# A change to a kernel

A Trainium2 kernel in raw Bass. Each change is traced through the code before it is run; then its result is given, and at the end why.

## The inputs

From the reference program:

~~~python
D_MODEL = 2048
BATCH = 1
SEQ = 256
DEPTH = 1
N_META = 16
CHUNK = 64
HG_CHUNK = 16
LEAD_PAD = CHUNK - N_META
EPS = 1e-6
NEG = -1e30
LB_FLOOR = 1e-30
HG_HEADS = 4
HG_KDIM = 128
HG_VDIM = 128
HG_KEY = HG_HEADS * HG_KDIM
HG_WIDTH = HG_HEADS * HG_VDIM
ML_HEADS = 4
ML_QK = 64
ML_V = 128
ML_QK_W = ML_HEADS * ML_QK
ML_WIDTH = ML_HEADS * ML_V
GATE_CAP = 15.0
SSM_HEADS = 16
SSM_HEADDIM = 64
SSM_WIDTH = SSM_HEADS * SSM_HEADDIM
SSM_STATE = 128
SSM_GROUPS = 4
SSM_BC = SSM_GROUPS * SSM_STATE
CONV_W = 4
CONV_CH = SSM_WIDTH + 2 * SSM_BC
D_MIX = HG_WIDTH + ML_WIDTH + SSM_WIDTH
IN_SPLITS = (HG_KEY, HG_KEY, HG_WIDTH, HG_WIDTH,
             ML_QK_W, ML_QK_W, ML_WIDTH, ML_WIDTH, ML_HEADS, ML_HEADS,
             SSM_WIDTH, CONV_CH, SSM_HEADS)
D_IN = sum(IN_SPLITS)
N_GROUPS_MOE = 4
EXPERTS_PER_GROUP = 8
N_EXPERTS = N_GROUPS_MOE * EXPERTS_PER_GROUP
TOP_K = 2
D_EXPERT = 512
MOE_BLOCK = 128
kernel_name = 'hymba_hgrn2_mlstm_ssd_hmoe'
~~~

The reference program's inputs, by name, type and shape:

~~~text
x: float32 [1, 256, 2048]
meta_tokens: float32 [16, 2048]
hg_lb_logits: float32 [1, 512]
norm_mix_w: float32 [1, 2048]
w_in: float32 [1, 2048, 6680]
hg_norm_w: float32 [1, 512]
ml_b_i: float32 [1, 4]
ml_b_f: float32 [1, 4]
ml_norm_w: float32 [1, 512]
ssm_conv_w: float32 [1, 4, 2048]
ssm_conv_b: float32 [1, 2048]
ssm_dt_bias: float32 [1, 16]
ssm_a_log: float32 [1, 16]
ssm_d: float32 [1, 16]
ssm_norm_w: float32 [1, 1024]
w_out: float32 [1, 2048, 2048]
norm_ffn_w: float32 [1, 2048]
moe_w_group: float32 [1, 2048, 4]
moe_b_group: float32 [1, 4]
moe_w_router: float32 [1, 4, 2048, 8]
moe_b_router: float32 [1, 4, 8]
moe_w1: float32 [1, 32, 2048, 512]
moe_w3: float32 [1, 32, 2048, 512]
moe_w2: float32 [1, 32, 512, 2048]
final_norm_w: float32 [2048]
~~~

## The kernel

This version passes the check below. Parts that the changes do not touch are left out, as marked.

~~~python
import numpy as np
import concourse.bass as bass
from concourse import mybir
from contextlib import ExitStack
class Steps:
    def __init__(self, eng, sem):
        self.eng, self.sem, self.n, self.reg, self.per = eng, sem, 0, None, 0
    def link(self, ins):
        ins.then_inc(self.sem, 1)
        self.n += 1
        self.eng.wait_ge(self.sem, self.n if self.reg is None else self.reg * self.per + self.n)
    def enter(self, reg, per):
        self.reg, self.per, self.before = reg, per, self.n
# ... lines 14 to 17 left out
def hymba_moe_layer(nc, x, meta_tokens, hg_lb_logits, norm_mix_w, w_in, hg_norm_w, ml_b_i, ml_b_f,
# ... lines 19 to 27 left out
    P = 128
    D = x.shape[2]
    NM = meta_tokens.shape[0]
    SEQ = x.shape[1]
    T = NM + SEQ
    KD = D // P
# ... lines 34 to 40 left out
    GRP, EPG = moe_w_router.shape[1], moe_w_router.shape[3]
    NE = GRP * EPG
    FE = moe_w1.shape[3]
    KF = FE // P
    NA = SEQ // P
    CAP = 32
    QR = P // CAP
    NB = SEQ // CAP
    NOV = (2 * SEQ) // (CAP + 1)
    NFB = (NB - 1) * NE
# ... lines 51 to 57 left out
    HQ, HF, HV, HG_, MQ, MK, MV, MO = 24, 28, 32, 36, 40, 42, 44, 48
# ... lines 59 to 67 left out
    PM, PF, PH_, PL, PS, PW, PB = 0, 16, 32, 36, 40, 48, 112
# ... lines 69 to 71 left out
    PW_ = WS0 + WS1 + WD
    ctx = ExitStack()
    with ctx:
        def sb(name, shape, dt=f32):
            return ctx.enter_context(nc.sbuf_tensor(name, shape, dt))
        def sem(name):
            return ctx.enter_context(nc.semaphore(name))
        RING = NSLOT * SLOT
# ... lines 80 to 82 left out
        hT = big[:, RING + KD * T:RING + 2 * KD * T].rearrange("p (k t) -> p k t", t=T)
# ... lines 84 to 90 left out
        MC = P // NM
# ... lines 92 to 124 left out
        ident = sb("ident", [P, P])
        ones = sb("ones", [P, T])
        before = sb("before", [P, P])
        mcaus = sb("mcaus", [P, PW_])
        LV = [1, 2, 4, 8, 16, 32, 64]
        mlev = sb("mlev", [P, len(LV), P])
        par_rows = CBr[:, 0:P]
        lb_rows = CBr[:, P:2 * P]
        epsc = sb("epsc", [P, 1])
        fss = sb("fss", [P, NA, 4])
        frs = sb("frs", [P, NA])
        par = sb("par", [P, P + 4])
# ... lines 137 to 144 stand in the diff
        ss3 = sb("ss3", [P, NA + 1])
        dg = EPb[:, 0:NA * P].rearrange("p (a c) -> p a c", a=NA)
        dgm = EPb[:, NA * P:NA * P + NM]
        sel16 = EPb[:, NA * P + NM:NA * P + 2 * NM]
        gpart = EPb[:, 3 * P:3 * P + T]
        Rb = sb("Rb", [P, T])
        gX = sb("gX", [NFD, T])
        gA = hv[0:NFD, 0, 0:T]
        gZ = sb("gZ", [NFD, T])
        gQ = hv[0:NFD, 1, 0:T]
        gL = hv[0:MLH, 2, 0:T]
        gG = sb("gG", [MLH, T])
        colc = sb("colc", [P, NT, 2 * NFD + MLH])
        pb = [ctx.enter_context(nc.psum_tensor(f"bank{i}", [P, 512], f32)) for i in range(8)]
# ... lines 159 to 161 left out
        E_AT = (2 * SLOT, 4 * SLOT, 0, RING + KD * T)
        def eslot(j):
            return big[:, E_AT[j]:E_AT[j] + ESLOT]
        def part(lo, n):
            return pflat[:, lo:lo + n]
        assert E_AT[3] + ESLOT - RING - 2 * KD * T == 3840
        h2 = big[:, RING:RING + NA * D].rearrange("p (a d) -> p a d", a=NA)
        u2 = part(3840, NA * D).rearrange("p (a d) -> p a d", a=NA)
        xs = part(7936, 512)
        xsT = part(8448, 512).rearrange("p (j g s) -> p j g s", j=4, g=QR)
        hs1 = part(8960, 512)
        ssb = part(9472, KF * CAP)
# ... lines 174 to 180 stand in the diff
        wT = part(13376, NA * P)
        fout = big[:, E_AT[0]:E_AT[0] + NA * D].rearrange("p (a d) -> p a d", a=NA)
        fsq = big[:, E_AT[1]:E_AT[1] + NA * D].rearrange("p (a d) -> p a d", a=NA)
        rat = [9792, 10816]
        def ro(n):
            rat[0] += n
            assert rat[0] <= rat[1]
            return pflat[:, rat[0] - n:rat[0]]
        RK = sb("RK", [P, NA, NE])
        WE = sb("WE", [P, NA, NE])
        io_r = sb("io_r", [P, NB * CAP])
        io_e = sb("io_e", [P, NE])
        io_c = sb("io_c", [P, NFB])
# ... lines 194 to 200 stand in the diff
        ov_e = sb("ov_e", [P, NOV], i32)
        ov_b = sb("ov_b", [P, NOV], i32)
        ov_n = sb("ov_n", [P, 1], i32)
# ... lines 204 to 206 left out
        LWID = [T if h <= 8 or h == 2 * P else 2 * P for h in LH]
        PAR_DMAS = 10
# ... lines 209 to 215 stand in the diff
            "xv_T xv_ev e_ready e_exp sq_ready sum_ready rs_ready ssm_gated hsig hg_gate hlin hln z_gate "
            "hv_T hv_ev lv_d lv_e ml_e ml_exp ml_o ml_abs ml_h mo_gate hg_done "
            "nw_in wr_ready t_ps t_ev u2_ev ss_sq fw_in oh_ready wo_ready xs_ps xs_ev xT_ps xT_ev "
            "h1_ps h3_ps h1_ev h3_ev hT_ps silu_ev hT_ready wt_ev y_ps ys_ev cb_ps y_acc "
            "f_sq f_g f_rs f_act f_sum f_rms ss_sum rms2 "
# ... lines 221 to 224 left out
        X_IN = [sem(f"tokens_in{a}") for a in range(NA)]
        meta_in = sem("meta_in")
# ... lines 227 to 236 stand in the diff
        ohg = ro(NA * GRP).rearrange("p (a c) -> p a c", a=NA)
# ... lines 238 to 250 stand in the diff
            dve.wait_ge(s["lg_ready"], 1)
            for a in range(NA):
# ... lines 253 to 271 stand in the diff
                last = V.max(me_[:, a, :], e8[:, a, :])
            step.link(last)
            for a in range(NA):
                V.max_index(ie[:, a, :], me_[:, a, :], e8[:, a, :])
            V.tensor_tensor(rt_ex[:, :, GRP:GRP + 1], me_[:, :, 1:2], me_[:, :, 0:1], ALU.subtract).then_inc(s["gmax"], 1)
            dve.wait_ge(s["gmax"], 1)
            step.link(V.tensor_copy(ief, ie[:, :, 0:2]))
            step.link(V.scalar_tensor_tensor(ief, bc(igf, [P, NA, 2]), float(EPG), ief, ALU.mult, ALU.add))
            for j in range(2):
                last = V.tensor_tensor(OH[:, :, j, :], io_e[:, 0:NE].unsqueeze(1).to_broadcast([P, NA, NE]),
# ... lines 282 to 293 stand in the diff
            step.link(V.reciprocal(w01[:, :, 0:1], wden))
            step.link(V.tensor_tensor(w01[:, :, 1:2], w01[:, :, 0:1], rt_ex[:, :, GRP:GRP + 1], ALU.mult))
# ... lines 296 to 298 left out
            for a in range(NA):
                last = V.scalar_tensor_tensor(WE[:, a, :], OH[:, a, 1, :], w01[:, a, 1:2], WE[:, a, :],
                                              ALU.mult, ALU.add)
            step.link(last)
        AHEAD = 4
        def further_passes(V, step, i0):
            if i0 == 0:
                for b in range(1, NB):
                    last = V.tensor_scalar(F_[:, (b - 1) * NE:b * NE], cnt[:, :], float(CAP * b), None, ALU.is_gt)
# ... lines 308 to 311 left out
            for i in range(i0, NOV, AHEAD):
                step.link(V.scalar_tensor_tensor(S_, O_, float(i), F_, ALU.is_equal, ALU.mult))
                for q, src in enumerate((io_c, io_b)):
                    step.link(V.scalar_tensor_tensor(Sj, S_, 1.0, src[:, :], ALU.mult, ALU.mult,
                                                     accum_out=ovf[:, q, i:i + 1]))
            if i0 == AHEAD - 1:
                V.tensor_copy(ov_e[:, :], ovf[:, 0, :])
                V.tensor_copy(ov_b[:, :], ovf[:, 1, :]).then_inc(s["ov_ready"], 1)
# ... lines 320 to 331 left out
        def _(sp):
# ... lines 333 to 335 left out
            sp.dma_start(wg[:, :, NFD:NFD + MLH],
                         w_in[0, :, C_IF:C_IF + MLH].rearrange("(k p) c -> p k c", p=P)).then_inc(s["gatew_in"], 16)
            sp.dma_start(wg[:, :, 0:MLH],
                         w_in[0, :, C_IF + MLH:C_Z].rearrange("(k p) c -> p k c", p=P)).then_inc(s["gatew_in"], 16)
            sp.dma_start(wg[:, :, MLH:NFD],
                         w_in[0, :, C_DT:C_DT + SSH].rearrange("(k p) c -> p k c", p=P)).then_inc(s["gatew_in"], 16)
            for c in range(1, (NIN + NOUT) // 2):
                if c == 12:
# ... lines 344 to 350 stand in the diff
                w, col = (w_in, COLS[2 * c]) if 2 * c < NIN else (w_out, P * (2 * c - NIN))
                sp.dma_start(wchunk(c % 2), columns(w, col)).then_inc((s["in_a"], s["in_b"])[c % 2], 16)
# ... lines 353 to 361 left out
            sp.wait_ge(s["t_ps"], 4 * NA)
# ... lines 363 to 378 left out
            sp.wait_ge(s["ov_ready"], 1)
            count = sp.value_load(ov_n[0:1, 0:1], min_val=0, max_val=NOV)
# ... lines 381 to 389 left out
            for a, q, done in ((0, 0, s["f_act"]), (0, 1, s["f_act"]), (1, 1, s["f_done"]), (1, 0, s["f_done"])):
                sp.wait_ge(done, 1 + (q if a == 0 else 1 - q))
                sp.dma_start(out[0, a * P:(a + 1) * P, q * 1024:(q + 1) * 1024],
                             fout[:, a, q * 1024:(q + 1) * 1024]).then_inc(s["out_sem"], 16)
            sp.wait_ge(s["out_sem"], 64)
        @block.gpsimd
        def _(pool):
# ... lines 397 to 400 left out
            V.affine_select(out=ident[:, :], in_=ident[:, :], compare_op=ALU.not_equal, fill=1.0, base=0,
                            pattern=[[-1, P]], channel_multiplier=1).then_inc(s["ident_ready"], 1)
# ... lines 403 to 414 left out
            V.tensor_tensor(sel16, selq[:, 0:NM], selq[:, NM:2 * NM], ALU.add).then_inc(s["selq_ready"], 1)
            step.link(V.memset(wg[:, :, NFD + MLH:32], 0.0))
            V.affine_select(out=before[:, :], in_=before[:, :], compare_op=ALU.is_gt, fill=0.0, base=0,
                            pattern=[[1, P]], channel_multiplier=-1)
            for c, n in ((0, P), (WS0, P), (WS0 + WS1, TL)):
                V.affine_select(out=mcaus[:, c:c + n], in_=mcaus[:, c:c + n], compare_op=ALU.is_ge, fill=0.0,
                                base=0, pattern=[[1, n]], channel_multiplier=-1)
            for li, h in enumerate(LV):
                m = mlev[:, li, :].rearrange("p (b r h) -> p b r h", r=2, h=h)[:, :, 1, :]
                step.link(V.memset(m, 1.0))
                step.link(V.affine_select(out=m, in_=m, compare_op=ALU.is_ge, fill=0.0, base=0,
                                          pattern=[[-2 * h, P // (2 * h)], [0, h]], channel_multiplier=1))
# ... lines 427 to 434 stand in the diff
            V.iota(io_b[:, :], pattern=[[CAP, NB - 1], [0, NE]], base=CAP, channel_multiplier=0,
                   allow_small_or_imprecise_dtypes=True).then_inc(s["iotas"], 1)
# ... lines 437 to 441 left out
            def spread_rows(dst, r0, n):
                return pool.dma_start(dst.rearrange("p r t -> p (r t)"),
                                      rows_d[r0:r0 + n, :].rearrange("r t -> (r t)").partition_broadcast(P))
            for p in range(SSH // 2):
                if p >= 3:
                    pool.wait_ge(s["e_ready"], p - 2)
                spread_rows(ssm_rows[p % 3], 2 * p, 2).then_inc(ssm_rows_in[p % 3], 16)
                if p == 2:
# ... lines 450 to 463 stand in the diff
            for j in range(6):
                a, d = j // 4, j % 4
                pool.wait_ge(s["y_acc"], count * 8 + (8 * (NE - 1) + j + 1))
                V.tensor_tensor(fout[:, a, d * 512:(d + 1) * 512], h2[:, a, d * 512:(d + 1) * 512],
                                fw[:, d * 512:(d + 1) * 512], ALU.mult).then_inc(s["f_g"], 1)
        @block.scalar
        def _(act):
# ... lines 471 to 474 left out
            for c in range(MC):
                act.dma_start(xmeta[NM * c:NM * (c + 1), :],
                              meta_tokens[:, c * (D // MC):(c + 1) * (D // MC)]).then_inc(meta_in, 16)
            par_dmas = [(par_rows[PF:PF + 16, :], norm_ffn_w[0].rearrange("(r c) -> r c", c=P)),
# ... lines 479 to 481 left out
                        (par_rows[PW:PW + 64, :], ssm_conv_w[0].rearrange("j (r c) -> (j r) c", c=P)),
                        (par_rows[PB:PB + 16, :], ssm_conv_b[0].rearrange("(r c) -> r c", c=P)),
# ... lines 484 to 490 stand in the diff
            act.wait_ge(s["params_zeroed"], 1)
            V.activation(spare[:, 0:1], epsc[:, :], ACT.Ln)
            def row_squares(a):
                src = xin[:, a, :] if a < NA else xmeta
                act.wait_ge(X_IN[a] if a < NA else meta_in, 16 if a < NA else 16 * MC)
                junk = big[:, RING + a * D:RING + a * D + (D if a < NA else D // MC)]
                V.activation(junk, src, ACT.Square, accum_out=ss3[:, a:a + 1]).then_inc(s["sums_in"], 1)
            def token_rows(i):
                a, g = i // 4, i % 4
                act.wait_ge(s["v_ev"], i + 1)
                V.activation(hT[:, 4 * g:4 * g + 4, NM + a * P:NM + (a + 1) * P],
                             pb[i % 4][:, :].rearrange("p (k t) -> p k t", k=4), ACT.Copy).then_inc(s["x_ev"], 1)
# ... lines 503 to 516 left out
            V.activation(Rb[:, :], Rb[:, :], ACT.Exp, scale=-0.5).then_inc(s["rms_ready"], 1)
            for dst, src in ((gcols[0:MLH, 0:1], ml_b_f), (gcols[MLH:NFD, 0:1], ssm_dt_bias),
                             (gcols[MLH:NFD, 1:2], ssm_a_log), (gcols[0:MLH, 2:3], ml_b_i)):
                act.dma_start(dst, src[0].rearrange("(r c) -> r c", c=1)).then_inc(s["gate_cols_in"], 16)
# ... lines 521 to 528 left out
            V.activation(gpart, pb[5][:, 0:T], ACT.Copy).then_inc(s["gate_sb"], 1)
# ... lines 530 to 532 left out
            V.activation(gL[:, :], pb[6][IG0:IG0 + MLH, 0:T], ACT.Tanh, scale=1.0 / 15, bias=gcols[0:MLH, 2:3]).then_inc(
                s["li_ready"], 1)
            act.wait_ge(s["fd_x"], 1)
            V.activation(gX[0:MLH, :], gX[0:MLH, :], ACT.Tanh, scale=1.0 / 15).then_inc(s["fd_tanh"], 1)
            act.wait_ge(s["fd_x"], 2)
            step.link(V.activation(gQ[:, :], gX[:, :], ACT.Abs))
            V.activation(gQ[:, :], gQ[:, :], ACT.Exp, scale=-1.0).then_inc(s["fd_e"], 1)
            act.wait_ge(s["em_t"], 1)
            V.activation(gZ[0:MLH, :], gZ[0:MLH, :], ACT.Exp, scale=-1.0).then_inc(s["em_exp"], 1)
# ... lines 542 to 548 left out
            def v_out(c):
                a, n = c % 3, TT[c % 3][1]
                act.wait_ge(s["hv_T"], c + 1)
                V.activation((hv, mv)[c // 3][0:n, a, :], pb[(7, 7, 7, 4, 5, 4)[c]][0:n, :],
                             ACT.Copy).then_inc(s["hv_ev"], 1)
            def x_out(m):
                a, part = m // 2, m % 2
                n = TT[a][1]
                act.wait_ge(s["xv_T"], m + 1)
                V.activation(xv[0:n, a, part * 512:(part + 1) * 512], pb[4 + m % 4][0:n, :],
                             ACT.Copy).then_inc(s["xv_ev"], 1)
# ... lines 560 to 564 left out
            def gate_exp(h):
                act.wait_ge(s["ml_e"], h + 1)
                V.activation(E2[:, h % 2, 0:WS0 + WS1], E2[:, h % 2, 0:WS0 + WS1], ACT.Exp, scale=-1.0)
                V.activation(E2[0:TL, h % 2, WS0 + WS1:PW_], E2[0:TL, h % 2, WS0 + WS1:PW_], ACT.Exp,
                             scale=-1.0).then_inc(s["ml_exp"], 1)
# ... lines 570 to 572 left out
            def squares(made, count, src, sq):
                act.wait_ge(made, count)
                V.activation(sq, src, ACT.Square).then_inc(s["sq_ready"], 1)
            def inverse_rms(no, tiles, rs):
                for g in range(4):
                    act.wait_ge(s["sum_ready"], 4 * no + g + 1)
                    last = V.activation(rs[:, g, :], pb[4 + g][:, 0:T], ACT.Ln, scale=1.0 / (P * tiles),
                                        bias=epsc[:, 0:1])
                step.link(last)
                V.activation(rs[:, :, :], rs[:, :, :], ACT.Exp, scale=-0.5).then_inc(s["rs_ready"], 1)
# ... lines 583 to 586 left out
            V.activation(proj[:, HF:HF + 4, :], proj[:, HF:HF + 4, :], ACT.Sigmoid, scale=-1.0).then_inc(s["hsig"], 1)
# ... lines 588 to 628 left out
            for u in range(40, 48):
# ... lines 630 to 640 left out
                if u == 47:
                    act.wait_ge(s["in_ev"], 4 + 48)
                    V.activation(proj[:, Z0 + 4:Z0 + 8, :], proj[:, Z0 + 4:Z0 + 8, :], ACT.Silu).then_inc(s["z_gate"], 1)
# ... lines 644 to 678 stand in the diff
                             pb[2][:, :].rearrange("t (p k) -> t k p", k=KF), ACT.Copy).then_inc(s["h1_ev"], 1)
            def silu(n):
                act.wait_ge(s["hT_ps"], n + 1)
                V.activation(ssb, pb[4][:, 0:KF * CAP], ACT.Silu).then_inc(s["silu_ev"], 1)
            def rows_y(n):
# ... lines 684 to 711 stand in the diff
            rows_y(count + (NE - 1))
            def square(j):
                a, d = j // 4, j % 4
                act.wait_ge(s["y_acc"], count * 8 + (8 * (NE - 1) + j + 1))
                V.activation(fsq[:, a, d * 512:(d + 1) * 512], h2[:, a, d * 512:(d + 1) * 512], ACT.Square,
                             accum_out=fss[:, a, d:d + 1]).then_inc(s["f_sq"], 1)
            def root(a):
                act.wait_ge(s["f_sum"], a + 1)
                V.activation(frs[:, a:a + 1], frs[:, a:a + 1], ACT.Sqrt, scale=1.0 / D, bias=epsc[:, 0:1]).then_inc(
# ... lines 721 to 729 left out
            for q in range(2):
                V.activation(fout[:, 0, q * 1024:(q + 1) * 1024], fout[:, 0, q * 1024:(q + 1) * 1024], ACT.Copy,
                             scale=frs[:, 0:1]).then_inc(s["f_act"], 1)
        @block.vector
        def _(dve):
# ... lines 735 to 739 left out
            V.tensor_copy(par[:, PM:PM + KD], pb[5][:, 0:KD]).then_inc(s["mix_ev"], 1)
# ... lines 741 to 749 left out
            for h in range(2):
                V.tensor_tensor(vT.rearrange("p (c h) t -> p h c t", h=2)[:, h, :, 0:NM],
                                pb[4][:, h * P:(h + 1) * P].rearrange("p (c t) -> p c t", c=MC),
                                par[:, PM:PM + KD].rearrange("p (c h) -> p h c", h=2)[:, h, :].unsqueeze(2).to_broadcast(
                                    [P, MC, NM]), ALU.mult).then_inc(s["v_ev"], 1)
# ... lines 755 to 760 left out
            V.tensor_copy(par[:, KD:P + 4], pb[7][:, KD:P + 4]).then_inc(s["par_ev"], 1)
            dve.wait_ge(s["par_ev"], 1)
            V.tensor_tensor(lb4[:, 0, :], par[:, P:P + 4], par[:, P:P + 4], ALU.subtract).then_inc(s["lb_diff"], 1)
# ... lines 764 to 786 left out
            V.tensor_scalar(gX[:, :], pb[6][0:NFD, 0:T], gcols[:, 0:1], None, ALU.add).then_inc(s["fd_x"], 1)
# ... lines 788 to 845 left out
            def level_scale(l):
                dve.wait_ge(s["lv_e"], l + 1)
                wl, wr_ = halves(W[l % 2], l)
                kl, _ = halves(proj[:, HF:HF + 4, :], l)
                _, qr = halves(proj[:, HQ:HQ + 4, :], l)
# ... lines 851 to 916 left out
            def gate_scores(h):
# ... lines 918 to 927 left out
                V.tensor_tensor(P2[0:TL, h % 2, WS0 + WS1:PW_], P2[0:TL, h % 2, WS0 + WS1:PW_],
                                mcaus[0:TL, WS0 + WS1:PW_], ALU.mult).then_inc(s["ml_pt"], 1)
# ... lines 930 to 1015 left out
            dve.wait_ge(s["in_ev"], 4 + NIN)
            for h in range(MLH):
# ... lines 1018 to 1024 stand in the diff
                V.tensor_tensor(hT[:, u, NM:T], hT[:, u, NM:T], pb[u % 4][:, 0:SEQ], ALU.add).then_inc(s["in_ev"], 1)
            routing(dve, V, step)
            def tokens_hot(n, e, b):
                for a in range(NA):
                    last = V.tensor_scalar(oh[:, a, :], io_r[:, bass.ds(b, CAP)], RK[:, a, bass.ds(e, 1)],
                                           rs2[:, a:a + 1], ALU.is_equal, ALU.mult)
                last.then_inc(s["oh_ready"], 1)
            def weights_hot(n, e, b):
                for a in range(NA):
                    last = V.tensor_scalar(wo[:, a, :].rearrange("p (g s) -> p g s", g=QR),
                                           io_r[:, bass.ds(b, CAP)].unsqueeze(1).to_broadcast([P, QR, CAP]),
# ... lines 1036 to 1041 stand in the diff
                              pb[3][:, :].rearrange("t (p k) -> t k p", k=KF)).then_inc(s["h3_ev"], 1)
            def gated(n):
                dve.wait_ge(s["silu_ev"], n + 1)
                V.tensor_tensor(hTb, ssb, pb[4][:, KF * CAP:2 * KF * CAP], ALU.mult).then_inc(s["hT_ready"], 1)
            def sums(n, first=False, part=range(8), banks=SUM_BANKS):
                if not first and part[0] == 0:
                    dve.wait_ge(s["y_acc"], n * 8)
                for j in part:
                    a, d = j // 4, j % 4
                    dve.wait_ge(s["cb_ps"], n * 8 + (j + 1))
                    V.tensor_tensor(h2[:, a, d * 512:(d + 1) * 512], h2[:, a, d * 512:(d + 1) * 512],
                                    pb[banks[j]][:, :], ALU.add).then_inc(s["y_acc"], 1)
            def spread_out(n):
                V.tensor_copy(wT, pb[4][:, 2 * KF * CAP:2 * KF * CAP + NA * P]).then_inc(s["wt_ev"], 1)
            tokens_hot(0, 0, 0)
            weights(dve, V, step)
# ... lines 1058 to 1077 stand in the diff
            for n in range(1, AHEAD):
                hidden3(n)
# ... lines 1080 to 1085 stand in the diff
                further_passes(V, step, n)
            with dve.Fori(AHEAD, NE - 3) as i:
# ... lines 1088 to 1093 stand in the diff
            hidden3(NE - 2)
            gated(NE - 2)
            sums(NE - 3)
            spread_out(NE - 2)
            dve.wait_ge(s["ov_ready"], 1)
            count = dve.value_load(ov_n[0:1, 0:1], min_val=0, max_val=NOV)
            sums(NE - 2)
            with dve.If(count > 0):
                with dve.Fori(0, count) as i:
                    e = dve.value_load(ov_e[0:1, bass.ds(i, 1)], min_val=0, max_val=NE - 1)
# ... lines 1104 to 1109 stand in the diff
                    sums(i + (NE - 1))
# ... lines 1111 to 1116 stand in the diff
            def mean(a):
                dve.wait_ge(s["f_sq"], 4 * a + 4)
                V.tensor_reduce(frs[:, a:a + 1], fss[:, a, :], AX.X, ALU.add).then_inc(s["f_sum"], 1)
# ... lines 1120 to 1122 left out
            sums(last, part=range(6), banks=LAST_BANKS)
            mean(0)
            sums(last, part=range(6, 8), banks=LAST_BANKS)
# ... lines 1126 to 1129 left out
            dve.wait_ge(s["y_acc"], count * 8 + 8 * NE)
            dve.wait_ge(s["fw_in"], 16)
            V.scalar_tensor_tensor(fout[:, 1, 1024:2048], h2[:, 1, 1024:2048], frs[:, 1:2], fw[:, 1024:2048],
                                   ALU.mult, ALU.mult).then_inc(s["f_done"], 1)
            dve.wait_ge(s["f_g"], 6)
            V.tensor_scalar(fout[:, 1, 0:1024], fout[:, 1, 0:1024], frs[:, 1:2], None, ALU.mult).then_inc(s["f_done"], 1)
        @block.tensor
        def _(pe):
            V = nc.tensor
            def product(outs, pairs, start=True, stop=True):
                n = len(pairs)
                for j, (a, b) in enumerate(pairs):
                    last = V.matmul(outs, a, b, start=start and j == 0, stop=stop and j == n - 1)
                return last
            pe.wait_ge(s["ident_ready"], 1)
            pe.wait_ge(s["mix_in"], 16)
            V.transpose(pb[5][:, 0:KD], par_rows[0:KD, :], ident[0:KD, 0:KD]).then_inc(s["mix_T"], 1)
# ... lines 1147 to 1167 left out
            V.transpose(pb[7][:, P:P + 4], lb_rows[0:4, :], ident[0:4, 0:4]).then_inc(s["par_T"], 1)
            def tile(u):
# ... lines 1170 to 1181 left out
                product(pb[u % 4][:, f:T], [(wchunk(c % 2)[:, k, u % 2 * P:(u % 2 + 1) * P], src[:, k, f:T])
                                            for k in range(KD)]).then_inc(s["in_tile"], 1)
# ... lines 1184 to 1281 left out
            for u in range(3):
                tile(u)
                if u == 1:
                    pe.wait_ge(s["uT_ready"], 1)
                    pe.wait_ge(s["gatew_in"], 48)
# ... lines 1287 to 1371 left out
            def by_rows(k):
                pe.wait_ge(s["in_ev"], 4 + NIN + k + 1)
# ... lines 1374 to 1383 stand in the diff
                if k == KD - 1:
                    last.then_inc(s["lg_ready"], 1)
# ... lines 1386 to 1401 left out
                by_rows(u - NIN - 1)
            by_rows(NOUT - 1)
# ... lines 1404 to 1412 stand in the diff
                    for g in range(QR):
                        last = V.matmul(pb[0][CAP * g:CAP * (g + 1), :], oh[:, a, :], u2[:, a, g * 512:(g + 1) * 512],
                                        start=a == 0, stop=a == NA - 1)
                last.then_inc(s["xs_ps"], 1)
            def turn_tokens(n):
                pe.wait_ge(s["xs_ev"], n + 1)
                for j in range(4):
                    last = V.transpose(pb[0][:, j * P:(j + 1) * P], xs[:, j * P:(j + 1) * P], ident[:, :])
                last.then_inc(s["xT_ps"], 1)
            def up(n, slots, counts, settled=None):
                pe.wait_ge(s["xT_ev"], n + 1)
# ... lines 1424 to 1446 left out
            def down(n, slot_, count, second=None):
                pe.wait_ge(s["hT_ready"], n + 1)
                pe.wait_ge(m_in[slot_], count)
# ... lines 1450 to 1457 left out
            def combine(n, first=False, banks=SUM_BANKS):
# ... lines 1459 to 1462 left out
                for j in range(8):
# ... lines 1464 to 1466 left out
                    V.matmul(pb[banks[j]][:, :], wT[CAP * g:CAP * (g + 1), a * P:(a + 1) * P],
                             ysb[CAP * g:CAP * (g + 1), :], start=True, stop=True).then_inc(s["cb_ps"], 1)
            def places(e):
                return [((3 * e + r) % 4, 16 * ((3 * e + r) // 4 + 1)) for r in range(3)]
            def one(n, at, ahead=True, before=True, settled=None, second=None, first=False):
# ... lines 1472 to 1475 left out
                if ahead:
                    turn_tokens(n + 1)
# ... lines 1478 to 1484 stand in the diff
            up(1, [places(1)[0][0], places(1)[1][0]], [places(1)[0][1], places(1)[1][1]])
            tokens(2)
# ... lines 1487 to 1497 left out
            pe.wait_ge(s["ov_ready"], 1)
            count = pe.value_load(ov_n[0:1, 0:1], min_val=0, max_val=NOV)
# ... lines 1500 to 1538 left out
~~~

## The check

Each version is built for the chip and then run in the instruction-level simulator with its race detector on. The run must end, and the outputs must be finite and agree with the reference within bounds. A version can fail by a data race, a semaphore race, a deadlock, NaN or inf, wrong values, a read of memory that it has not written, or a refusal by the build. The simulator fills memory that was never written with NaN and refuses most reads of bytes that still belong to an earlier tile.

## Change 1, to the kernel above

~~~diff
--- before.py
+++ after.py
@@ -137,8 +137,9 @@
         lb4 = sb("lb4", [P, 4, 4])
         wg = sb("wg", [P, KD, 32])
         gsel = sb("gsel", [P, IG0 + MLH])
-        wr = sb("wr", [P, KD, 36])
-        brow = sb("brow", [P, 36])
+        wr = sb("wr", [P, KD, 40])
+        brow = sb("brow", [P, 40])
+        nwc = sb("nwc", [P, KD])
         dB = sb("dB", [P, SSH])
         dcol = sb("dcol", [P, SSH // 2])
         gcols = sb("gcols", [NFD, 4])
@@ -174,7 +175,6 @@
         hTb = part(9600, KF * CAP)
         hs3 = part(9792, 512)
         ysb = part(10304, 512)
-        nwrow = part(10880, D)
         fw = part(10880, D)
         oh = part(13056, NA * CAP).rearrange("p (a s) -> p a s", a=NA)
         wo = part(13120, NA * P).rearrange("p (a c) -> p a c", a=NA)
@@ -194,7 +194,7 @@
         io_b = sb("io_b", [P, NFB])
         selq = sb("selq", [P, CAP])
         cnt = sb("cnt", [P, NE])
-        ss2 = sb("ss2", [P, NA, 4])
+        ss2 = sb("ss2", [P, NA, 5])
         rs2 = sb("rs2", [P, NA])
         ssum = sb("ssum", [P, NA])
         spare = sb("spare", [P, 2])
@@ -209,7 +209,7 @@
         HEADS_AT = [[e for e in range(SSH) if 3 + e * 12 // SSH == u] for u in range(16)]
         LEVELS_AT = [[-1, 0], [1, 2], [3, 4], [5, 6], [7, 8]]
         s = {n: sem(n) for n in (
-            "rs2 iotas gmax pairs ranks gmax_e ov_ready gatew_in f_done out_sem "
+            "rs2 iotas counted t3_ps gmax pairs ranks gmax_e ov_ready gatew_in f_done out_sem "
             "par_in routerw_in in_a in_b in_ev pool_steps "
             "ident_ready consts act_steps conv_done params_zeroed rms_ready gate_cols_in lb_diff lb_exp "
             "alog_exp gf_ready gcols_ready li_ready fd_x fd_tanh fd_e em_t em_exp in_tile conv_acc "
@@ -227,10 +227,11 @@
         ssm_rows_in = [sem(f"ssm_rows_in{j}") for j in range(3)]
         m_in = [sem(f"expert_in{j}") for j in range(4)]
         half_in = sem("second_half_in")
-        LG = GRP + NE
+        GW = 8
+        LG = GW + NE
         L = ro(NA * LG).rearrange("p (a c) -> p a c", a=NA)
         rt_ex = ro(NA * 5).rearrange("p (a c) -> p a c", a=NA)
-        g8, e8, mg, me_ = (ro(NA * 8).rearrange("p (a c) -> p a c", a=NA) for _ in range(4))
+        e8, mg, me_ = (ro(NA * 8).rearrange("p (a c) -> p a c", a=NA) for _ in range(3))
         ig, ie = (ro(NA * 8).bitcast(u32).rearrange("p (a c) -> p a c", a=NA) for _ in range(2))
         igf, gsum, wden = (ro(NA).rearrange("p (a c) -> p a c", a=NA) for _ in range(3))
         ief, w01 = (ro(NA * 2).rearrange("p (a c) -> p a c", a=NA) for _ in range(2))
@@ -238,13 +239,14 @@
         esel = ro(NA * NE).rearrange("p (a g e) -> p a g e", a=NA, g=GRP)
         OH = ro(NA * 2 * NE).rearrange("p (a j e) -> p a j e", a=NA, j=2)
         chosen = ro(NA * NE).rearrange("p (a e) -> p a e", a=NA)
-        F_, O_, S_, Sj = (part(10880 + i * NFB, NFB) for i in range(4))
-        ovf = part(10880 + 4 * NFB, 2 * NOV).rearrange("p (a c) -> p a c", a=2)
+        old = mlev[:, :, :].rearrange("p l c -> p (l c)")
+        F_, O_, S_, Sj = (old[:, i * NFB:(i + 1) * NFB] for i in range(4))
+        ovf = mcaus[:, 0:2 * NOV].rearrange("p (a c) -> p a c", a=2)
         def routing(dve, V, step):
             def bc(ap, shape):
                 return ap.to_broadcast(shape)
-            V.memset(g8, -3e38)
-            dve.wait_ge(s["ss_sq"], 4 * NA)
+            dve.wait_ge(s["iotas"], 1)
+            dve.wait_ge(s["ss_sq"], 5 * NA)
             V.tensor_reduce(ssum[:, :].unsqueeze(2), ss2[:, :, :], AX.X, ALU.add).then_inc(s["ss_sum"], 1)
             dve.wait_ge(s["rms2"], 1)
             step.link(V.reciprocal(rs2[:, :], rs2[:, :]))
@@ -253,19 +255,17 @@
                 last = V.scalar_tensor_tensor(L[:, a, :], pb[(4, 7)[a]][:, 0:LG], rs2[:, a:a + 1],
                                               brow[:, :], ALU.mult, ALU.add)
             step.link(last)
-            step.link(V.tensor_copy(g8[:, :, 0:GRP], L[:, :, 0:GRP]))
             for a in range(NA):
-                last = V.max(mg[:, a, :], g8[:, a, :])
+                last = V.max(mg[:, a, :], L[:, a, 0:GW])
             step.link(last)
             for a in range(NA):
-                last = V.max_index(ig[:, a, :], mg[:, a, :], g8[:, a, :])
+                last = V.max_index(ig[:, a, :], mg[:, a, :], L[:, a, 0:GW])
             step.link(last)
             step.link(V.tensor_copy(igf, ig[:, :, 0:1]))
             V.tensor_tensor(rt_ex[:, :, 0:GRP], L[:, :, 0:GRP], bc(mg[:, :, 0:1], [P, NA, GRP]), ALU.subtract)
-            dve.wait_ge(s["iotas"], 1)
             step.link(V.tensor_tensor(ohg, io_e[:, 0:GRP].unsqueeze(1).to_broadcast([P, NA, GRP]),
                                       bc(igf, [P, NA, GRP]), ALU.is_equal))
-            step.link(V.tensor_tensor(esel, L[:, :, GRP:LG].rearrange("p a (g e) -> p a g e", g=GRP),
+            step.link(V.tensor_tensor(esel, L[:, :, GW:LG].rearrange("p a (g e) -> p a g e", g=GRP),
                                       ohg.unsqueeze(3).to_broadcast([P, NA, GRP, EPG]), ALU.mult))
             step.link(V.tensor_reduce(e8, esel.rearrange("p a g e -> p a e g"), AX.X, ALU.add))
             for a in range(NA):
@@ -282,12 +282,12 @@
                                        bc(ief[:, :, j:j + 1], [P, NA, NE]), ALU.is_equal)
             step.link(last)
             V.tensor_tensor(chosen, OH[:, :, 0, :], OH[:, :, 1, :], ALU.add).then_inc(s["pairs"], 1)
-            dve.wait_ge(s["ranks"], 1)
+            dve.wait_ge(s["ranks"], NA)
             step.link(V.scalar_tensor_tensor(RK[:, :, :], pb[7][:, 0:NA * NE].rearrange("p (a e) -> p a e", a=NA), 1.0,
                                              chosen, ALU.add, ALU.mult))
-            step.link(V.tensor_scalar(RK[:, :, :], RK[:, :, :], -1.0, None, ALU.add))
         def weights(dve, V, step):
-            step.link(V.tensor_copy(cnt[:, :], pb[7][:, NA * NE:(NA + 1) * NE]))
+            dve.wait_ge(s["counted"], 1)
+            step.link(V.tensor_copy(cnt[:, :], pb[2][:, 0:NE]))
             dve.wait_ge(s["gmax_e"], 1)
             step.link(V.tensor_reduce(gsum, rt_ex[:, :, 0:GRP], AX.X, ALU.add))
             step.link(V.scalar_tensor_tensor(wden, rt_ex[:, :, GRP:GRP + 1], 1.0, gsum, ALU.add, ALU.mult))
@@ -344,7 +344,7 @@
                     sp.dma_start(wr[:, :, 0:GRP],
                                  moe_w_group[0].rearrange("(k p) g -> p k g", p=P)).then_inc(s["routerw_in"], 16)
                     for g in range(GRP):
-                        sp.dma_start(wr[:, :, GRP + g * EPG:GRP + (g + 1) * EPG],
+                        sp.dma_start(wr[:, :, GW + g * EPG:GW + (g + 1) * EPG],
                                      moe_w_router[0, g].rearrange("(k p) e -> p k e", p=P)).then_inc(s["routerw_in"], 16)
                 if c >= 2:
                     sp.wait_ge(s["in_tile"], 2 * c - 2)
@@ -427,8 +427,10 @@
                 last = V.affine_select(out=m, in_=m, compare_op=ALU.is_ge, fill=0.0, base=h - 1,
                                        pattern=[[2 * h, P // (2 * h)], [0, h]], channel_multiplier=-1)
             last.then_inc(s["consts"], 1)
+            V.memset(wr[:, :, GRP:GW], 0.0)
+            V.memset(brow[:, GRP:GW], -3e38)
             V.iota(io_e[:, :], pattern=[[1, NE]], base=0, channel_multiplier=0, allow_small_or_imprecise_dtypes=True)
-            V.iota(io_r[:, :], pattern=[[1, NB * CAP]], base=0, channel_multiplier=0,
+            V.iota(io_r[:, :], pattern=[[1, NB * CAP]], base=1, channel_multiplier=0,
                    allow_small_or_imprecise_dtypes=True)
             V.iota(io_c[:, :], pattern=[[0, NB - 1], [1, NE]], base=0, channel_multiplier=0,
                    allow_small_or_imprecise_dtypes=True)
@@ -450,14 +452,6 @@
                     spread_rows(gate_rows, SSH, MLH).then_inc(s["gate_rows_in"], 16)
             pool.wait_ge(s["e_ready"], SSH // 2)
             spread_rows(floor_rows, SSH + MLH, MLH).then_inc(s["floor_rows_in"], 16)
-            pool.wait_ge(s["nw_in"], 16)
-            for g in range(4):
-                for a in range(NA):
-                    pool.wait_ge(s["t_ev"], NA * g + a + 1)
-                    V.tensor_tensor(u2[:, a, :].rearrange("t (c p) -> t c p", p=P)[:, :, 32 * g:32 * (g + 1)],
-                                    h2[:, a, g * 512:(g + 1) * 512].rearrange("t (q c) -> t c q", c=16),
-                                    nwrow[:, g * 512:(g + 1) * 512].rearrange("t (q c) -> t c q", c=16),
-                                    ALU.mult).then_inc(s["u2_ev"], 1)
             pool.wait_ge(s["ov_ready"], 1)
             count = pool.value_load(ov_n[0:1, 0:1], min_val=0, max_val=NOV)
             pool.wait_ge(s["fw_in"], 16)
@@ -484,7 +478,7 @@
                         (lb_rows[0:4, :], hg_lb_logits[0].rearrange("(r c) -> r c", c=P)),
                         (dB[:, :], ssm_d[0].partition_broadcast(P)),
                         (brow[:, 0:GRP], moe_b_group[0].partition_broadcast(P)),
-                        (brow[:, GRP:GRP + NE], moe_b_router[0].rearrange("g e -> (g e)").partition_broadcast(P))]
+                        (brow[:, GW:LG], moe_b_router[0].rearrange("g e -> (g e)").partition_broadcast(P))]
             for dst, src in par_dmas:
                 act.dma_start(dst, src).then_inc(s["par_in"], 16)
             assert len(par_dmas) == PAR_DMAS
@@ -644,35 +638,43 @@
                     den_abs(3)
             tile_out(48, ACT.Sigmoid)
             squares(s["ml_h"], MLH, mlo, sqH)
-            act.dma_start(nwrow, norm_ffn_w[0].partition_broadcast(P)).then_inc(s["nw_in"], 16)
+            act.dma_start(fw, final_norm_w.partition_broadcast(P)).then_inc(s["fw_in"], 16)
+            act.dma_start(nwc[:, :], norm_ffn_w[0].rearrange("(p c) -> p c", c=KD)).then_inc(s["nw_in"], 16)
             tile_out(49, ACT.Sigmoid)
             squares(s["ssm_gated"], 1, proj[:, Z0:Z0 + 8, :], sq8)
             inverse_rms(1, 1, rs4)
             tile_out(50, ACT.Sigmoid)
             inverse_rms(2, 2, rs4z)
             tile_out(51, ACT.Sigmoid)
+            def token_squares(a, rows, sums_to, junk):
+                V.activation(junk, rows, ACT.Square, accum_out=sums_to).then_inc(s["ss_sq"], 1)
+            def token_copies(a, rows, k0, n):
+                V.activation(u2[:, a, :].rearrange("t (c p) -> t c p", p=P)[:, :, 8 * k0:8 * (k0 + n)],
+                             rows.rearrange("t (q c) -> t c q", c=KD), ACT.Copy).then_inc(s["u2_ev"], 1)
+                V.activation(h2[:, a, k0 * P:(k0 + n) * P], rows, ACT.Copy).then_inc(s["t_ev"], 1)
             for g in range(4):
+                n = 4 if g < 3 else 3
                 if g:
                     act.wait_ge(s["ss_sq"], NA * g)
-                if g == 3:
-                    V.activation(spare[:, 0:1], epsc[:, :], ACT.Sqrt)
                 for a in range(NA):
-                    act.wait_ge(s["t_ps"], NA * g + a + 1)
-                    V.activation((xs, hs1)[a], pb[5 + a][:, :], ACT.Square,
-                                 accum_out=ss2[:, a, g:g + 1]).then_inc(s["ss_sq"], 1)
-                if g == 3:
-                    act.wait_ge(s["ss_sum"], 1)
-                    V.activation(rs2[:, :], ssum[:, :], ACT.Sqrt, scale=1.0 / D, bias=epsc[:, 0:1]).then_inc(s["rms2"], 1)
+                    act.wait_ge(s["t_ps"] if g < 3 else s["t3_ps"], (NA * g if g < 3 else 0) + a + 1)
+                    token_squares(a, pb[5 + a][:, 0:n * P], ss2[:, a, g:g + 1], (xs, hs1)[a][:, 0:n * P])
                 for a in range(NA):
-                    V.activation(h2[:, a, g * 512:(g + 1) * 512], pb[5 + a][:, :], ACT.Copy).then_inc(s["t_ev"], 1)
+                    token_copies(a, pb[5 + a][:, 0:n * P], 4 * g, n)
+            V.activation(spare[:, 0:1], epsc[:, :], ACT.Sqrt)
+            act.wait_ge(s["ss_sq"], 4 * NA)
+            for a in range(NA):
+                act.wait_ge(s["t_ps"], 3 * NA + a + 1)
+                token_squares(a, pb[a][:, 0:P], ss2[:, a, 4:5], (xs, hs1)[a][:, 0:P])
+            act.wait_ge(s["ss_sum"], 1)
+            V.activation(rs2[:, :], ssum[:, :], ACT.Sqrt, scale=1.0 / D, bias=epsc[:, 0:1]).then_inc(s["rms2"], 1)
+            for a in range(NA):
+                token_copies(a, pb[a][:, 0:P], KD - 1, 1)
             act.wait_ge(s["gmax"], 1)
             V.activation(rt_ex, rt_ex, ACT.Exp).then_inc(s["gmax_e"], 1)
             def tokens_out(n):
                 act.wait_ge(s["xs_ps"], n + 1)
                 V.activation(xs, pb[0][:, :], ACT.Copy).then_inc(s["xs_ev"], 1)
-            def turned_out(n):
-                act.wait_ge(s["xT_ps"], n + 1)
-                V.activation(xsT.rearrange("p j g s -> p (j g s)"), pb[0][:, :], ACT.Copy).then_inc(s["xT_ev"], 1)
             def hidden1(n):
                 act.wait_ge(s["h1_ps"], n + 1)
                 V.activation(hs1.rearrange("t (k p) -> t k p", p=P),
@@ -684,28 +686,23 @@
                 act.wait_ge(s["y_ps"], n + 1)
                 V.activation(ysb, pb[5][:, :], ACT.Copy).then_inc(s["ys_ev"], 1)
             tokens_out(0)
-            turned_out(0)
             with act.Fori(0, NE - 2) as i:
                 hidden1(i)
                 tokens_out(i + 1)
                 silu(i)
-                turned_out(i + 1)
                 rows_y(i)
             hidden1(NE - 2)
             silu(NE - 2)
             act.wait_ge(s["ov_ready"], 1)
-            act.dma_start(fw, final_norm_w.partition_broadcast(P)).then_inc(s["fw_in"], 16)
             count = act.value_load(ov_n[0:1, 0:1], min_val=0, max_val=NOV)
             rows_y(NE - 2)
             with act.If(count > 0):
                 with act.Fori(0, count) as i:
                     tokens_out(i + (NE - 1))
-                    turned_out(i + (NE - 1))
                     hidden1(i + (NE - 1))
                     silu(i + (NE - 1))
                     rows_y(i + (NE - 1))
             tokens_out(count + (NE - 1))
-            turned_out(count + (NE - 1))
             hidden1(count + (NE - 1))
             silu(count + (NE - 1))
             V.activation(spare[:, 1:2], epsc[:, :], ACT.Sqrt)
@@ -1018,7 +1015,8 @@
                 last = V.tensor_tensor(proj[:, MO + h, :], proj[:, MO + h, :], mlo[:, h, :], ALU.mult)
             last.then_inc(s["norm_done"], 1)
             dve.wait_ge(s["routerw_in"], 80)
-            V.tensor_tensor(wr[:, :, :], wr[:, :, :], par[:, PF:PF + KD].unsqueeze(2).to_broadcast([P, KD, 36]),
+            dve.wait_ge(s["iotas"], 1)
+            V.tensor_tensor(wr[:, :, :], wr[:, :, :], par[:, PF:PF + KD].unsqueeze(2).to_broadcast([P, KD, LG]),
                             ALU.mult).then_inc(s["wr_ready"], 1)
             for u in range(NOUT):
                 dve.wait_ge(s["in_tile"], NIN + u + 1)
@@ -1036,6 +1034,11 @@
                                            RK[:, a, bass.ds(e, 1)], WE[:, a, bass.ds(e, 1)],
                                            ALU.is_equal, ALU.mult)
                 last.then_inc(s["wo_ready"], 1)
+            def turned_out(n):
+                dve.wait_ge(s["xT_ps"], n + 1)
+                V.tensor_tensor(xsT, pb[0][:, :].rearrange("p (j g s) -> p j g s", j=4, g=QR),
+                                nwc[:, :].rearrange("p (g j) -> p j g", g=QR).unsqueeze(3).to_broadcast(
+                                    [P, 4, QR, CAP]), ALU.mult).then_inc(s["xT_ev"], 1)
             def hidden3(n):
                 dve.wait_ge(s["h3_ps"], n + 1)
                 V.tensor_copy(hs3.rearrange("t (k p) -> t k p", p=P),
@@ -1058,20 +1061,24 @@
             weights_hot(0, 0, 0)
             dve.wait_ge(s["xs_ps"], 1)
             tokens_hot(1, 1, 0)
+            dve.wait_ge(s["nw_in"], 16)
+            turned_out(0)
             def expert(n, first=False):
                 hidden3(n)
                 dve.wait_ge(s["xs_ps"], n + 2)
                 tokens_hot(n + 2, n + 2, 0)
                 gated(n)
+                turned_out(n + 1)
                 if not first:
                     sums(n - 1)
                 spread_out(n)
                 weights_hot(n + 1, n + 1, 0)
-            dve.wait_ge(s["t_ev"], 4 * NA)
+            dve.wait_ge(s["t_ev"], 5 * NA)
             hidden3(0)
             dve.wait_ge(s["xs_ps"], 2)
             tokens_hot(2, 2, 0)
             gated(0)
+            turned_out(1)
             spread_out(0)
             weights_hot(1, 1, 0)
             further_passes(V, step, 0)
@@ -1080,6 +1087,7 @@
                 dve.wait_ge(s["xs_ps"], n + 2)
                 tokens_hot(n + 2, n + 2, 0)
                 gated(n)
+                turned_out(n + 1)
                 sums(n - 1, n == 1)
                 spread_out(n)
                 weights_hot(n + 1, n + 1, 0)
@@ -1088,6 +1096,7 @@
                 expert(i)
             hidden3(NE - 3)
             gated(NE - 3)
+            turned_out(NE - 2)
             sums(NE - 4)
             spread_out(NE - 3)
             weights_hot(NE - 2, NE - 2, 0)
@@ -1104,6 +1113,7 @@
                     b = dve.value_load(ov_b[0:1, bass.ds(i, 1)], min_val=0, max_val=CAP * (NB - 1))
                     tokens_hot(i + (NE - 1), e, b)
                     weights_hot(i + (NE - 1), e, b)
+                    turned_out(i + (NE - 1))
                     hidden3(i + (NE - 1))
                     gated(i + (NE - 1))
                     spread_out(i + (NE - 1))
@@ -1111,6 +1121,7 @@
             last = count + (NE - 1)
             tokens_hot(last, NE - 1, 0)
             weights_hot(last, NE - 1, 0)
+            turned_out(last)
             hidden3(last)
             gated(last)
             spread_out(last)
@@ -1374,10 +1385,12 @@
                 if k % 4 == 0 and k:
                     pe.wait_ge(s["t_ev"], NA * (k // 4))
                 for a in range(NA):
-                    last = V.transpose(pb[5 + a][:, (k % 4) * P:(k % 4 + 1) * P],
-                                       hT[:, k, NM + a * P:NM + (a + 1) * P], ident[:, :])
+                    dst = pb[a][:, 0:P] if k == KD - 1 else pb[5 + a][:, (k % 4) * P:(k % 4 + 1) * P]
+                    last = V.transpose(dst, hT[:, k, NM + a * P:NM + (a + 1) * P], ident[:, :])
                     if k % 4 == 3:
                         last.then_inc(s["t_ps"], 1)
+                    if k == KD - 2:
+                        last.then_inc(s["t3_ps"], 1)
                 for a in range(NA):
                     last = V.matmul(pb[(4, 7)[a]][:, 0:LG], hT[:, k, NM + a * P:NM + (a + 1) * P], wr[:, k, :],
                                     start=k == 0, stop=k == KD - 1)
@@ -1404,9 +1417,9 @@
             pe.wait_ge(s["pairs"], 1)
             for a in range(NA):
                 product(pb[7][:, a * NE:(a + 1) * NE],
-                        [(ones[:, 0:P], chosen[:, j, :]) for j in range(a)] + [(before[:, :], chosen[:, a, :])])
-            product(pb[7][:, NA * NE:(NA + 1) * NE],
-                    [(ones[:, 0:P], chosen[:, a, :]) for a in range(NA)]).then_inc(s["ranks"], 1)
+                        [(ones[:, 0:P], chosen[:, j, :]) for j in range(a)] + [(before[:, :], chosen[:, a, :])]
+                        ).then_inc(s["ranks"], 1)
+            product(pb[2][:, 0:NE], [(ones[:, 0:P], chosen[:, a, :]) for a in range(NA)]).then_inc(s["counted"], 1)
             def tokens(n):
                 pe.wait_ge(s["oh_ready"], n + 1)
                 for a in range(NA):
@@ -1478,7 +1491,8 @@
                 if before:
                     combine(n - 1)
                 down(n, *at[2], second)
-            pe.wait_ge(s["u2_ev"], 4 * NA)
+            pe.wait_ge(s["u2_ev"], 5 * NA)
+            pe.wait_ge(s["t_ev"], 5 * NA)
             tokens(0)
             turn_tokens(0)
             one(0, places(0), before=False, second=16, first=True)
~~~

### Trace

1. Hunks in order.
- `wr`, `brow` widen to 40 columns; new `nwc` [128,16]; `nwrow` removed; `ss2` gets 5 columns.
- New semaphores `counted`, `t3_ps`; `GW = 8`, `LG = 40`; `g8` removed.
- `F_, O_, S_, Sj` move into `mlev`, `ovf` into `mcaus`.
- `routing`: waits `iotas` 1, `ss_sq` 10; max over `L[:, a, 0:8]`; `ranks` waited to 2; the -1 step is removed; `cnt` comes from `pb[2]` after `counted`.
- SP loads router weights at column 8. Pool memsets `wr[:, :, 4:8]` and `brow[:, 4:8]`; `io_r` base 1; the Pool `u2` loop is removed.
- ACT: `fw` DMA moved early, `nwc` DMA added, `u2` now written by ACT, fifth group from `pb[a]`, `turned_out` removed.
- DVE: `turned_out` added with the `nwc` product. PE: k=15 transposes into `pb[0]`, `pb[1]`; split `ranks`; waits `u2_ev` 10, `t_ev` 10.

2. Sizes. `mlev` is 7*128 = 896 columns; NFB = 7*32 = 224, and 4*224 = 896 fits exactly. NOV = 512//33 = 15, so `ovf` takes 30 columns of `mcaus`. The `ro` area gains 8 for `L` and loses 16 for `g8`. The readers of `mlev` and `mcaus` belong to the mixer, which precedes `norm_done` and the output projection, while `further_passes` runs after `h3_ps` 1. `fw` lands at 10880, where `nwrow` was loaded from the same ACT position, and `F_` has left that range.

3. Padding. Are the two memsets complete before DVE reads them? The `iotas` increment sits on the later `io_b` iota, which already covered the unlinked `io_e`, `io_r`, `io_c` iotas. The new `dve.wait_ge(s["iotas"], 1)` precedes the `wr` product. The DMAs write columns 0:4 and 8:40, disjoint from 4:8. Padded logits are 0*rs2 - 3e38, finite, and never win the max.

4. Counts. `ss_sq`: 2 per group, 5 groups = 10 = `5 * NA`. `u2_ev` and `t_ev` likewise reach 10. `t_ps` rises at k=3,7,11,15 to 8; `t3_ps` reaches 2 at k=14. ACT waits `t_ps` 1,2 / 3,4 / 5,6, `t3_ps` 1,2, then `t_ps` 7,8. PE waits `t_ev` 2,4,6 at k=4,8,12. The chain `ss_sq` 10, `ss_sum`, `rms2`, last copies has no cycle, since `t_ev` 10 is needed only after `pairs`.

5. k=15 transposes into `pb[0]`, `pb[1]`. These banks also hold output tiles `pb[u % 4]`: DVE u=12 reads `pb[0]`, u=13 reads `pb[1]`. `by_rows(15)` waits `in_ev` at `4 + NIN + 16`, which covers all sixteen evacuations. The next writer of `pb[0]` is `tokens(0)`, behind `pe.wait_ge(s["t_ev"], 5 * NA)`. `pb[2]` (u=14) is free by the same `in_ev` wait when the count product writes it.

6. Group 3: ACT reads `pb[5+a][:, 0:384]` after `t3_ps` a+1. For a=0, PE is then writing `pb[6]`, `pb[4]`, `pb[7]`, `pb[0]`, `pb[1]`, all other banks. Junk `xs`/`hs1` rewrites are ordered by `ss_sq` waits at 2, 4, 6, 8. Later writers of `pb[5]`, `pb[6]` follow `t_ev` 10.

7. Values of `u2`. Old: u2[c*128+p] = h[16p+c]*nw[16p+c], p in 32g:32g+32. New: `8*k0 : 8*(k0+n)` with k0=4g gives the same p range; g=3 gives 96:120 (384 = 24*16), the last gives 120:128. In `tokens`, `pb[0]` row 32g+s, column j*128+p holds feature 16p+4g+j. After the transpose, element (p; j,g,s) needs nw[16p+4g+j]; `nwc[p, c] = nw[16p+c]` read as `"p (g j) -> p j g"` gives c = 4g+j. The weight matches.

8. Ranks. Old RK = (rank+1)*chosen - 1 against `io_r` from 0; new RK = (rank+1)*chosen against `io_r` from 1. Unchosen 0 matches nothing. `ranks` 2 follows both products, and PE writes `pb[7]` no more before DVE reads it.

9. `cnt` read of `pb[2]` against the first `up`, whose h1 lands in `pb[2]` (read by `hidden1`). `up(0)` waits `xT_ev` 1, now incremented by DVE `turned_out(0)`, which follows the linked `cnt` copy. Ordered.

10. `turned_out` moved from ACT to DVE. Deadlock question: DVE order is `gated(n)`, `turned_out(n+1)`, `sums(n-1)`. PE in `one(n)` issues `turn_tokens(n+1)` before `combine(n-1)` and `down(n)`. `gated(n)` needs `hT_ps` n+1; ACT's old order `silu(i)`, `turned_out(i+1)` had the same dependence. `turn_tokens(n+1)` needs `xs_ev` n+2 from ACT, which precedes `silu(n)`. To start, `combine(n-1)` needs `wt_ev` and `y_acc` from earlier DVE trips; its later `y_acc` waits are met by `sums(n-1)` of the same trip. No cycle is seen. `xT_ev` counts: 0, 1, 2..4 in the unrolled trips n=1..3, 5..29 in the loop i=4..28, then 30, overflow, last; each index occurs once.

11. What orders did ACT program order supply? `tokens(n+2)` writes `pb[0]` after `up(n+1)` or after its own `oh_ready`. The printed prologue is `up(1, ...)` then `tokens(2)`, and `up(1)` waits `xT_ev` 2, so DVE's read is done. ACT `tokens_out(n+2)` reads `pb[0]` after `xs_ps`, which follows that. For n=0, `one(0)` calls `up(0)` first; the position of `tokens(n+1)` in `one` lies in lines left out. DVE `turned_out(n)` writes `xsT`, read by `up(n-1)`; `xT_ps` n+1 is raised by transposes issued after `up(n-1)`, and the Trainium skill, "TensorE: Matmul & The Clock Gate", states that matmuls finish in program order. ACT's write of `xs` follows `xs_ps`, raised after the previous transposes.

12. Overflow loop. DVE: `tokens_hot`, `weights_hot`, `turned_out`, `hidden3`. `turned_out(m)` needs `tokens(m)`, `tokens_out(m)`, `turn_tokens(m)`. ACT reaches `tokens_out(31)` after `rows_y(30)`, needing `y_ps` 31, which needs `gated(30)`, already issued. PE's `combine(30)` is consumed by `sums(NE - 2)` before the loop. The PE lines here are left out; the printed ones show no cycle.

13. Legality. `turned_out` has one PSUM input, a broadcast SBUF input and three free dims [4,4,32]. ACT copies use two free dims. `V.max` has 8 columns as before. The `nwc` DMA has 64-byte contiguous rows, waited by `nw_in` 16 before `turned_out(0)`. `fw_in` reaches 16 once and keeps its Pool and DVE waits.

14. Removed -1 step: `RK` is still produced by a linked instruction before `tokens_hot(0)`. The removed Pool loop took `nw_in` and `t_ev` waits; `h2` readers keep `t_ev` 10 on DVE. The `u2` write region was previously gated by `t_ev`, now by `t_ps`, one step earlier on the same chain. SP's `t_ps` 8 wait still means all transposes of `hT` are done.

15. No certain fault is found. The riskiest new access is DVE's read of `pb[0]` in `turned_out` against PE's next `tokens`, closed by `pe.wait_ge(s["xT_ev"], n + 1)` in `up`; the `pb[2]` count read closes on the same line. Residual risk lies in the unprinted PE loop. The forecast is a pass.

Verdict before the run: it passes the check (chance of passing: 66 in 100).

### Result

The version passed the check. It also gave the right result on a Trainium2 chip.

## Why change 1 passed

A near version failed with a data race:

~~~text
PsumBankConflict: PSUM bank conflict (core 0): Activation READ(bank0) and the earlier PE WRITE(bank0) both use PSUM bank 0, partitions 0-31, and nothing orders them: the earlier instruction is PE instruction #1484 and engine Activation is only synchronized with PE instructions through #1483.
Prior Instruction I-3926 :  PE Matmult out=[dt.float32@bank0_set+128:[[512, 128], [1, 128]]] in=[dt.float32@ident_set:[[128, 128], [1, 128]], dt.float32@big_set+33152:[[47424, 128], [1, 128]]] start_tensor_calc=True stop_tensor_calc=True is_transpose=True tile_size=(128, 128) tile_position=(0, 0)  update:S[t_ps]++1
[cut]
~~~

From that version to this one:

~~~diff
--- before.py
+++ after.py
@@ -288,5 +288,5 @@
         def weights(dve, V, step):
             dve.wait_ge(s["counted"], 1)
-            step.link(V.tensor_copy(cnt[:, :], pb[1][:, 0:NE]))
+            step.link(V.tensor_copy(cnt[:, :], pb[2][:, 0:NE]))
             dve.wait_ge(s["gmax_e"], 1)
             step.link(V.tensor_reduce(gsum, rt_ex[:, :, 0:GRP], AX.X, ALU.add))
@@ -666,9 +666,9 @@
             for a in range(NA):
                 act.wait_ge(s["t_ps"], 3 * NA + a + 1)
-                token_squares(a, pb[0][:, a * P:(a + 1) * P], ss2[:, a, 4:5], (xs, hs1)[a][:, 0:P])
+                token_squares(a, pb[a][:, 0:P], ss2[:, a, 4:5], (xs, hs1)[a][:, 0:P])
             act.wait_ge(s["ss_sum"], 1)
             V.activation(rs2[:, :], ssum[:, :], ACT.Sqrt, scale=1.0 / D, bias=epsc[:, 0:1]).then_inc(s["rms2"], 1)
             for a in range(NA):
-                token_copies(a, pb[0][:, a * P:(a + 1) * P], KD - 1, 1)
+                token_copies(a, pb[a][:, 0:P], KD - 1, 1)
             act.wait_ge(s["gmax"], 1)
             V.activation(rt_ex, rt_ex, ACT.Exp).then_inc(s["gmax_e"], 1)
@@ -1386,5 +1386,5 @@
                     pe.wait_ge(s["t_ev"], NA * (k // 4))
                 for a in range(NA):
-                    dst = pb[0][:, a * P:(a + 1) * P] if k == KD - 1 else pb[5 + a][:, (k % 4) * P:(k % 4 + 1) * P]
+                    dst = pb[a][:, 0:P] if k == KD - 1 else pb[5 + a][:, (k % 4) * P:(k % 4 + 1) * P]
                     last = V.transpose(dst, hT[:, k, NM + a * P:NM + (a + 1) * P], ident[:, :])
                     if k % 4 == 3:
@@ -1420,5 +1420,5 @@
                         [(ones[:, 0:P], chosen[:, j, :]) for j in range(a)] + [(before[:, :], chosen[:, a, :])]
                         ).then_inc(s["ranks"], 1)
-            product(pb[1][:, 0:NE], [(ones[:, 0:P], chosen[:, a, :]) for a in range(NA)]).then_inc(s["counted"], 1)
+            product(pb[2][:, 0:NE], [(ones[:, 0:P], chosen[:, a, :]) for a in range(NA)]).then_inc(s["counted"], 1)
             def tokens(n):
                 pe.wait_ge(s["oh_ready"], n + 1)
~~~

The most fragile place is the new fifth group. At k = 15 PE issues two transposes, each raising `t_ps`, to 7 and then 8. ACT starts its a = 0 read after `act.wait_ge(s["t_ps"], 3 * NA + a + 1)`, that is at 7, while the a = 1 transpose may still be writing.

The deciding rule is in the Trainium skill, "PSUM — Partial Sum Buffer": two engines in one bank and quadrant at once collide, even at different columns. The message applies the same rule.

The line `dst = pb[a][:, 0:P] if k == KD - 1` keeps it right, with ACT reading `pb[a][:, 0:P]`. After `t_ps` 7, PE still writes `pb[1]`, `pb[4]`, `pb[7]` and, for the count product, `pb[2]`, and returns to `pb[0]` only behind `pe.wait_ge(s["t_ev"], 5 * NA)`.

The near version wrote both blocks into `pb[0][:, a * P:(a + 1) * P]`. The message's I-3926 is a transpose to `bank0_set+128` that raises `t_ps`: the a = 1 block. ACT was synchronized only through #1483, likely the a = 0 transpose. The ACT instruction is not named; it is likely `token_squares` for a = 0. The wait is the same in both versions, and only the separate banks make it sufficient. The near version on a chip: not run.

The trace in hindsight. The forecast was right.

Steps 4 and 5 held the deciding facts: waits at `t_ps` 7, 8, and one bank per block. Neither tested ACT's read of `pb[0]` against the a = 1 transpose; step 6 made that test only for group 3. Step 15 ranked `turned_out` as riskiest, while the near version broke at the k = 15 banks.

Left-out lines carried step 2 (readers of `mlev`, `mcaus`), step 11 ("`one(0)` calls `up(0)` first") and step 12 (PE's overflow code). Step 3 leaned on the passing code for `iotas` covering the memsets. The run shows no race or deadlock there on the checked inputs.

To carry over. When a change redirects TensorE outputs that another engine reads one at a time, each after its own semaphore count, list the TensorE writes still pending at that count and check that none is in the reader's PSUM bank and quadrant; different columns do not separate them.
